# Encoder tail split into half-row pieces: the last layer's residual add, the final RMS norm, the final gain load and the output store

A Trainium2 kernel in raw Bass, reviewed for correctness before it was run.

## The reference

~~~python
import math
import jax, jax.numpy as jnp
from jax import lax
import numpy as np
D_MODEL = 1024
BATCH = 1
SEQ = 256
DEPTH = 2
GRID_W = 64
HEAD_DIM = 64
ATTN_HEADS = 8
ATTN_KV_HEADS = 2
ATTN_WIDTH = ATTN_HEADS * HEAD_DIM
KV_WIDTH = ATTN_KV_HEADS * HEAD_DIM
HY_HEADS = 4
HY_WIDTH = HY_HEADS * HEAD_DIM
HY_ORDER = 2
FN_GROUPS = 4
FN_WIDTH = FN_GROUPS * HEAD_DIM
D_MIX = ATTN_WIDTH + HY_WIDTH + FN_WIDTH
HY_PROJ = (HY_ORDER + 1) * HY_WIDTH
IN_COLS = ATTN_WIDTH + 2 * KV_WIDTH + HY_PROJ + FN_WIDTH
Q_BLOCK = 128
ROPE_THETA = 10000.0
SHORT_CONV = 3
HY_BANDS = 8
HY_POS_FEATS = 1 + 2 * HY_BANDS
HY_FILTER_WIDTH = 64
HY_FILTERS = HY_ORDER * 2 * HY_WIDTH
HY_FAST_DECAY_PCT = 0.3
HY_SLOW_DECAY_PCT = 1.5
HY_DECAY_TARGET = 1e-2
PEER_KEYS = 128
PEER_EXPERTS = PEER_KEYS * PEER_KEYS
PEER_HEADS = 8
PEER_DK = 256
PEER_TOPK = 16
PEER_TOKEN_BLOCK = 128
EPS = 1e-6
kernel_name = 'hybrid_attn_hyena_fnet_peer_encoder'
def rmsnorm(x, g):
    xf = x.astype(jnp.float32)
    y = xf * lax.rsqrt(jnp.mean(xf * xf, axis=-1, keepdims=True) + EPS)
    return (y * g.astype(jnp.float32)).astype(x.dtype)
def axial_rope_tables(L):
    rows_n = L // GRID_W
    row = jnp.repeat(jnp.arange(rows_n), GRID_W).astype(jnp.float32)
    col = jnp.tile(jnp.arange(GRID_W), rows_n).astype(jnp.float32)
    n_freq = HEAD_DIM // 4
    inv = ROPE_THETA ** (-jnp.arange(n_freq, dtype=jnp.float32) / n_freq)
    ang = jnp.stack([row[:, None] * inv, col[:, None] * inv], axis=1)
    return jnp.cos(ang), jnp.sin(ang)
def apply_axial_rope(x, cos, sin):
    B, L, H, _ = x.shape
    xr = x.astype(jnp.float32).reshape(B, L, H, 2, 2, HEAD_DIM // 4)
    c = cos[None, :, None]
    s = sin[None, :, None]
    x1, x2 = xr[..., 0, :], xr[..., 1, :]
    out = jnp.stack([x1 * c - x2 * s, x2 * c + x1 * s], axis=-2)
    return out.reshape(B, L, H, HEAD_DIM).astype(x.dtype)
def attention_group(q, k, v, q_g, k_g, cos, sin):
    B, L, _ = q.shape
    rep = ATTN_HEADS // ATTN_KV_HEADS
    q = apply_axial_rope(rmsnorm(q.reshape(B, L, ATTN_HEADS, HEAD_DIM), q_g), cos, sin)
    k = apply_axial_rope(rmsnorm(k.reshape(B, L, ATTN_KV_HEADS, HEAD_DIM), k_g), cos, sin)
    v = v.reshape(B, L, ATTN_KV_HEADS, HEAD_DIM)
    n_blk = L // Q_BLOCK
    qb = q.reshape(B, n_blk, Q_BLOCK, ATTN_KV_HEADS, rep, HEAD_DIM).transpose(1, 0, 2, 3, 4, 5)
    scale = HEAD_DIM ** -0.5
    def block(qi):
        s = jnp.einsum('bqgrd,bkgd->bgrqk', qi, k).astype(jnp.float32) * scale
        p = jax.nn.softmax(s, axis=-1).astype(v.dtype)
        return jnp.einsum('bgrqk,bkgd->bqgrd', p, v)
    out = lax.map(block, qb)
    return out.transpose(1, 0, 2, 3, 4, 5).reshape(B, L, ATTN_WIDTH)
def short_conv(u, w, b):
    L = u.shape[1]
    pad = SHORT_CONV // 2
    up = jnp.pad(u, ((0, 0), (pad, pad), (0, 0)))
    y = b
    for j in range(SHORT_CONV):
        y = y + up[:, j:j + L] * w[j]
    return y
def hyena_filter_spectra(L, w1, b1, f1, w2, b2, f2, w3):
    t = jnp.linspace(0.0, 1.0, L, dtype=jnp.float32)[:, None]
    bands = jnp.arange(1, HY_BANDS + 1, dtype=jnp.float32)
    ang = 2.0 * math.pi * t * bands
    z = jnp.concatenate([t, jnp.sin(ang), jnp.cos(ang)], axis=-1)
    h = jnp.sin(f1 * (z @ w1.astype(jnp.float32) + b1))
    h = jnp.sin(f2 * (h @ w2.astype(jnp.float32) + b2))
    h = (h @ w3.astype(jnp.float32)).reshape(L, HY_ORDER, 2, HY_WIDTH)
    rates = jnp.linspace(-math.log(HY_DECAY_TARGET) / HY_SLOW_DECAY_PCT,
                         -math.log(HY_DECAY_TARGET) / HY_FAST_DECAY_PCT, HY_WIDTH, dtype=jnp.float32)
    h = h * jnp.exp(-t[:, :, None, None] * rates)
    h = h * lax.rsqrt(jnp.sum(h * h, axis=(0, 2), keepdims=True) + EPS)
    fwd, bwd = h[:, :, 0], h[:, :, 1]
    k_full = jnp.concatenate([fwd, jnp.zeros_like(fwd[:1]), bwd[1:][::-1]], axis=0)
    return jnp.fft.rfft(k_full, n=2 * L, axis=0)
def long_conv(u, kf, bias):
    L = u.shape[1]
    uf = jnp.fft.rfft(u, n=2 * L, axis=1)
    y = jnp.fft.irfft(uf * kf[None], n=2 * L, axis=1)[:, :L]
    return y + u * bias
def hyena_group(proj, conv_w, conv_b, kf, bias):
    u = short_conv(proj, conv_w, conv_b).astype(jnp.float32)
    v, x1, x2 = jnp.split(u, HY_ORDER + 1, axis=-1)
    z = v
    for n, gate in enumerate((x1, x2)):
        z = gate * long_conv(z, kf[:, n], bias[n].astype(jnp.float32))
    return z
def fourier_group(u, w, b):
    B, L, _ = u.shape
    ug = u.astype(jnp.float32).reshape(B, L, FN_GROUPS, HEAD_DIM)
    f = jnp.fft.fft2(ug, axes=(1, 3), norm='ortho').real
    y = jnp.einsum('blgd,gde->blge', f, w.astype(jnp.float32)).reshape(B, L, FN_WIDTH)
    return y + b.astype(jnp.float32)
def peer(x, w_query, sub_keys, u_tab, v_tab):
    B, L, D = x.shape
    T = B * L
    xt = x.reshape(T, D)
    q = (xt @ w_query).reshape(T, PEER_HEADS, 2, PEER_DK // 2)
    s = jnp.einsum('thpd,phkd->thpk', q, sub_keys).astype(jnp.float32)
    s_top, i_top = lax.top_k(s, PEER_TOPK)
    cand = (s_top[:, :, 0, :, None] + s_top[:, :, 1, None, :]).reshape(T, PEER_HEADS, PEER_TOPK * PEER_TOPK)
    cand_idx = (i_top[:, :, 0, :, None] * PEER_KEYS + i_top[:, :, 1, None, :]).reshape(T, PEER_HEADS, PEER_TOPK * PEER_TOPK)
    best, pos = lax.top_k(cand, PEER_TOPK)
    idx = jnp.take_along_axis(cand_idx, pos, axis=-1)
    g = jax.nn.softmax(best, axis=-1)
    n_blk = T // PEER_TOKEN_BLOCK
    def block(args):
        xb, ib, gb = args
        ue = jnp.take(u_tab, ib, axis=0)
        a = jax.nn.gelu(jnp.einsum('thkd,td->thk', ue, xb).astype(jnp.float32), approximate=False)
        ve = jnp.take(v_tab, ib, axis=0)
        return jnp.einsum('thk,thkd->td', (gb * a).astype(ve.dtype), ve)
    out = lax.map(block, (xt.reshape(n_blk, PEER_TOKEN_BLOCK, D),
                          idx.reshape(n_blk, PEER_TOKEN_BLOCK, PEER_HEADS, PEER_TOPK),
                          g.reshape(n_blk, PEER_TOKEN_BLOCK, PEER_HEADS, PEER_TOPK)))
    return out.reshape(B, L, D).astype(x.dtype)
def setup_inputs(seed: int = 0) -> dict:
    key = jax.random.key(seed)
    ks = jax.random.split(key, 32)
    def nrm(k, shape, scale):
        return jax.random.normal(k, shape, jnp.float32) * scale
    def gain(k, shape):
        return 1.0 + 0.02 * jax.random.normal(k, shape, jnp.float32)
    return {
        'x': nrm(ks[0], (BATCH, SEQ, D_MODEL), 1.0),
        'norm1_g': gain(ks[1], (DEPTH, D_MODEL)),
        'w_in': nrm(ks[2], (DEPTH, D_MODEL, IN_COLS), D_MODEL ** -0.5),
        'q_norm_g': gain(ks[3], (DEPTH, HEAD_DIM)),
        'k_norm_g': gain(ks[4], (DEPTH, HEAD_DIM)),
        'hy_conv_w': nrm(ks[5], (DEPTH, SHORT_CONV, HY_PROJ), SHORT_CONV ** -0.5),
        'hy_conv_b': nrm(ks[6], (DEPTH, HY_PROJ), 0.02),
        'hy_w1': nrm(ks[7], (DEPTH, HY_POS_FEATS, HY_FILTER_WIDTH), HY_POS_FEATS ** -0.5),
        'hy_b1': nrm(ks[8], (DEPTH, HY_FILTER_WIDTH), 0.02),
        'hy_freq1': gain(ks[9], (DEPTH, HY_FILTER_WIDTH)),
        'hy_w2': nrm(ks[10], (DEPTH, HY_FILTER_WIDTH, HY_FILTER_WIDTH), HY_FILTER_WIDTH ** -0.5),
        'hy_b2': nrm(ks[11], (DEPTH, HY_FILTER_WIDTH), 0.02),
        'hy_freq2': gain(ks[12], (DEPTH, HY_FILTER_WIDTH)),
        'hy_w3': nrm(ks[13], (DEPTH, HY_FILTER_WIDTH, HY_FILTERS), HY_FILTER_WIDTH ** -0.5),
        'hy_bias': nrm(ks[14], (DEPTH, HY_ORDER, HY_WIDTH), 0.1),
        'fn_w': nrm(ks[15], (DEPTH, FN_GROUPS, HEAD_DIM, HEAD_DIM), HEAD_DIM ** -0.5),
        'fn_b': nrm(ks[16], (DEPTH, FN_WIDTH), 0.02),
        'mix_norm_g': gain(ks[17], (DEPTH, D_MIX)),
        'w_out': nrm(ks[18], (DEPTH, D_MIX, D_MODEL), D_MIX ** -0.5),
        'norm2_g': gain(ks[19], (DEPTH, D_MODEL)),
        'peer_w_query': nrm(ks[20], (DEPTH, D_MODEL, PEER_HEADS * PEER_DK), D_MODEL ** -0.5),
        'peer_sub_keys': nrm(ks[21], (DEPTH, 2, PEER_HEADS, PEER_KEYS, PEER_DK // 2), (PEER_DK // 2) ** -0.5),
        'peer_u': nrm(ks[22], (DEPTH, PEER_EXPERTS, D_MODEL), D_MODEL ** -0.5),
        'peer_v': nrm(ks[23], (DEPTH, PEER_EXPERTS, D_MODEL), PEER_HEADS ** -0.5),
        'final_g': gain(ks[24], (D_MODEL,)),
    }
def reference(x, norm1_g, w_in, q_norm_g, k_norm_g, hy_conv_w, hy_conv_b, hy_w1, hy_b1, hy_freq1,
              hy_w2, hy_b2, hy_freq2, hy_w3, hy_bias, fn_w, fn_b, mix_norm_g, w_out, norm2_g,
              peer_w_query, peer_sub_keys, peer_u, peer_v, final_g):
    L = x.shape[1]
    cos, sin = axial_rope_tables(L)
    o_k = ATTN_WIDTH
    o_v = o_k + KV_WIDTH
    o_h = o_v + KV_WIDTH
    o_f = o_h + HY_PROJ
    for l in range(DEPTH):
        h = rmsnorm(x, norm1_g[l])
        p = h @ w_in[l]
        a = attention_group(p[..., :o_k], p[..., o_k:o_v], p[..., o_v:o_h],
                            q_norm_g[l], k_norm_g[l], cos, sin)
        kf = hyena_filter_spectra(L, hy_w1[l], hy_b1[l], hy_freq1[l], hy_w2[l], hy_b2[l],
                                  hy_freq2[l], hy_w3[l])
        y = hyena_group(p[..., o_h:o_f], hy_conv_w[l], hy_conv_b[l], kf, hy_bias[l])
        f = fourier_group(p[..., o_f:], fn_w[l], fn_b[l])
        g = mix_norm_g[l]
        mixed = jnp.concatenate([
            rmsnorm(a, g[:ATTN_WIDTH]),
            rmsnorm(y.astype(x.dtype), g[ATTN_WIDTH:ATTN_WIDTH + HY_WIDTH]),
            rmsnorm(f.astype(x.dtype), g[ATTN_WIDTH + HY_WIDTH:]),
        ], axis=-1)
        x = x + mixed @ w_out[l]
        x = x + peer(rmsnorm(x, norm2_g[l]), peer_w_query[l], peer_sub_keys[l], peer_u[l], peer_v[l])
    return rmsnorm(x, final_g)
_drawn_inputs = setup_inputs
def setup_inputs(seed=0):
    import zlib
    import numpy as np
    out = dict(_drawn_inputs(seed))
    spreads = {}
    factors = {'hy_freq2': 2.676, 'final_g': 2.815}
    for name, (base, spread) in spreads.items():
        noise = np.random.default_rng([zlib.crc32(name.encode()), seed]).standard_normal(out[name].shape)
        drawn = base * np.exp(spread * noise) if base else spread * noise
        out[name] = __import__('jax').numpy.asarray(drawn.astype(out[name].dtype))
    for name, factor in factors.items():
        out[name] = (out[name] * factor).astype(out[name].dtype)
    return out
~~~

## The kernel before

This version passed the check below.

Parts that the change does not touch are left out, as marked.

~~~python
from contextlib import ExitStack
import concourse.bass as bass
from concourse import mybir
ALU = mybir.AluOpType
ACT = mybir.ActivationFunctionType
AX = mybir.AxisListType
F32 = mybir.dt.float32
F32R = mybir.dt.float32r
U32 = mybir.dt.uint32
P = 128
DEPTH = 2
SEQ = 256
D = 1024
TB = SEQ // P
DT = D // P
HEAD = 64
HEADS, KV_HEADS = 8, 2
A_W, KV_W, HY_W, FN_W = 512, 128, 256, 256
QKV = A_W + 2 * KV_W
CT = (3 * HY_W + FN_W) // P
IN_COLS = QKV + CT * P
PH, KEYS, TOPK = 8, 128, 16
HP = 2 * PH
PICKS = PH * TOPK
EPS = 1e-6
NEG = -3.0e38
INV_2PI = 0.15915494309189535
ROUND = 12582912.0
TWO_PI = (6.28125, 0.0019350051879882812, 3.019916050561733e-07)
SIN_MAX = 3.1415925
PV = {"g1": 0, "g2": 8, "gm": 16, "cw": 24, "cb": 42, "hb": 48, "fb": 52, "b1": 54, "f1": 55, "b2": 56, "f2": 57}
PV_N = 58
PM = {"w1": 0, "w2": 64, "w3": 128, "fw": 1152}
PM_N = 1408
KC = {"ident": 0, "iota": 128, "ones": 256, "cos": 384, "sin": 512, "neg_half": 640, "not_first": 641, "iota16": 642}
KC_N = 658
CF = {"z": 0, "decay": 256, "sin0": 768, "cosn": 1280, "bc": 1536, "bs": 1664}
CF_N = 1792
CD = {"cos": 0, "sin": 512, "icos": 1024, "isin": 1536, "fc": 2048, "fs": 2560}
CD_N = 3072
FILTER_C, FILTER_M = 0, 1792
DFT, GAIN_QK = 3200, 6272
LOADED_AHEAD = 6912
SINE, FILT, FILT_SQ, F_SUM, F_DIF, F_RN = 6912, 7936, 9984, 12032, 13056, 14080
PROBS_T, MIXED_SQ = 9984, 0
Y_SPEC, PROD = 8960, 19712
SPEC = 14592
ROPE_TAB = 17152
XN = 19712
PROBS = (6912, 7936, ROPE_TAB, ROPE_TAB + 1024)
P_QKV, P_T, FN_U = 21760, 23296, 24844
CONV, Z_T, ROPE, QN = 25356, 26892, 27404, 28684
Q_T, K_T, FN_P = 29964, 30988, 31500
QUERY_T = 0
UNIT_A = SPEC + 2048
SUBKEYS = SPEC
CAND, SCORES = 24576, 28672
B0, A0, O0, Q0, U0, V0, TILES = 0, 8, 16, 24, 40, 168, 296
OUT_ORDER = (6, 7, 0, 1, 2, 3, 4, 5)
EARLY = 40
GATE0, GROUPS = 48, 64
GATE1 = GATE0 + GROUPS
LO_POOL = 2 * (O0 + 8) + 2 * EARLY + 2 * GROUPS
LO_DVE = 2 * TILES - LO_POOL
UNIT_BANKS = (4, 6, 4, 6)
FNET_BANKS, ATTN_BANKS, HYENA_BANKS = ((4, 5), (6, 7)), ((1, 2), (3, 0)), ((4, 5), (6, 7))
FNET_SUMS, ATTN_SUMS, HYENA_SUMS = 7, 2, 7
PARAM_MATS, PARAM_PIECES, DFT_PIECES = 2, 5, 6
FOLLOWING = 1 + PARAM_PIECES + DFT_PIECES + 1
# ... lines 70 to 75 left out
def hybrid_encoder(nc, x_in, w_proj, sub_keys, tab_u, tab_v, pvec, pmat, gain_qk, kconst, cfilter,
                   cdft, final_g, out):
    with ExitStack() as ctx:
        def sb(name, shape, dt=F32):
            return ctx.enter_context(nc.sbuf_tensor(name, shape, dt))
        def sig(name, per_layer):
            return Signal(ctx.enter_context(nc.semaphore(name)), per_layer)
# ... lines 83 to 98 left out
        ps = ctx.enter_context(nc.psum_tensor("ps", [P, 8, 512], F32))
# ... lines 100 to 254 left out
        query_dve = sig("query_dve", 4)
        scores_ready = sig("scores_ready", 8)
        scores_act = sig("scores_act", 4)
        scores_dve = sig("scores_dve", 4)
        best_done = sig("best_done", 1)
        gate_exp = sig("gate_exp", 1)
        topk_done = sig("topk_done", 1)
        picksT_ready = sig("picksT_ready", 1)
        picksT_done = sig("picksT_done", 1)
        gelu_done = sig("gelu_done", 64)
        hot_i = sig("hot_i", 64)
        abs_done = sig("abs_done", GROUPS // 2)
        hot_j_act = sig("hot_j_act", GROUPS // 2)
        hot_j_dve = sig("hot_j_dve", GROUPS // 2)
        gates_ready = sig("gates_ready", 64)
        weighted = sig("weighted", 64)
        unit_set = sig("unit_set", 3)
        summed = sig("summed", (P - GATE0) // 2)
        gated = sig("gated", (P - GATE0) // 2)
        whi_done = sig("whi_done", 128)
        wlo_done = sig("wlo_done", 128)
        first_block = sig("first_block", 1)
        layer_done = sig("layer_done", TB)
        fin = sig("fin", 0)
        fg_in = sig("fg_in", 0)
        out_written = sig("out_written", 0)
        block = ctx.enter_context(nc.Block())
        def settled(eng):
            eng.drain()
        def half(buf, n, h, width=512):
            return buf[:, n % buf.shape[1], h * width:(h + 1) * width]
        def lo_count(n, h):
            if n < Q0:
                return lo_pool, 2 * n + h + 1
            return lo_dve, 2 * (n - Q0) + h + 1
        LO_E = 2 * Q0
        LO_G = 2 * Q0 + 2 * EARLY - 2 * GATE0
        LO_U = 2 * (U0 - Q0 - EARLY)
        LO_T = LO_U - 2 * GROUPS
        LO_V = 2 * (V0 - Q0 - EARLY) - 2 * GROUPS
        @block.sync
        def _(sp):
            def load_filter_inputs(layer):
                sp.dma_start(fc[:, 0:256], cfilter[:, 0:256]).then_inc(mlp_in.sem, 16)
                sp.dma_start(fm[:, 0:192], pmat[layer, :, 0:192]).then_inc(mlp_in.sem, 16)
# ... lines 300 to 339 left out
            for l in range(DEPTH):
# ... lines 341 to 374 left out
                with sp.Fori(EARLY // 4 + 1, GATE0 // 4 + 1) as i:
                    stream(i, tab_u, lo_dve, LO_U)
                with sp.Fori(GATE0 // 4 + 1, GATE1 // 4 + 1) as i:
                    stream(i, tab_u, lo_pool, LO_G)
                with sp.Fori(GATE1 // 4 + 1, 32) as i:
                    stream(i, tab_u, lo_dve, LO_T)
                with sp.Fori(0, 9) as i:
                    stream(i, tab_v, lo_dve, LO_V)
                for j in range(36, 52):
                    load_tile(j, tab_v, lo_dve, LO_V)
                    if j == 36:
                        sp.wait_ge(*at(whi_done, l, LOADED_AHEAD // SEQ + 1))
                        sp.wait_ge(*at(wlo_done, l, LOADED_AHEAD // SEQ + 1))
                    if following < DEPTH and j - 36 < FOLLOWING:
                        load_following(following, j - 36)
                with sp.Fori(13, 32) as i:
                    stream(i, tab_v, lo_dve, LO_V)
                if following < DEPTH:
                    for k in range(4):
                        sp.wait_ge(*at(lo_dve, l, LO_DVE + 2 * (k - 3)))
                        load_qkv(following, k)
            sp.wait_ge(*at(layer_done, DEPTH, TB))
            sp.dma_start(area(8192, D), final_g[:, :]).then_inc(fg_in.sem, 16)
            sp.wait_ge(fin.sem, 1)
            sp.dma_start(out.rearrange("(b p) d -> p b d", p=P), xn).then_inc(out_written.sem, 16)
            sp.wait_ge(out_written.sem, 16)
            sp.wait_ge(pv_in.sem, DEPTH * 16)
            sp.wait_ge(mlp_in.sem, DEPTH * 32)
            sp.wait_ge(params_in.sem, DEPTH * 16 * PARAM_PIECES)
            sp.wait_ge(dft_in.sem, DEPTH * 16 * DFT_PIECES)
            sp.wait_ge(gqk_in.sem, DEPTH * 16)
            for s in range(4):
                sp.wait_ge(raw_in[s].sem, DEPTH * raw_in[s].per_layer)
        @block.tensor
        def _(pe):
            mm, tr = nc.tensor.matmul, nc.tensor.transpose
            pe.wait_ge(const_in.sem, 16)
            for l in range(DEPTH):
                def in_halves(n, h):
                    signal, count = lo_count(n, h)
                    pe.wait_ge(*at(signal, l, count))
                def keep_clock(n, bank):
                    for _ in range(n):
                        mm(ps[:, bank, 0:P], ident, ident, start=True, stop=True)
                def filter_layer_1(m, bank):
                    pe.wait_ge(*at(mlp_in, m, 32))
                    mm(ps[0:64, bank, 0:256], fm[0:17, PM["w1"]:PM["w1"] + 64], fc[0:17, CF["z"]:CF["z"] + 256],
# ... lines 422 to 460 left out
                def channels(k):
                    for h in range(2):
                        in_halves(A0 + k, h)
                        for c in range(4 * h, 4 * h + 4):
# ... lines 465 to 470 left out
                            last = mm(bank, lo, x_hi[:, k, :], start=False, stop=(k == DT - 1), skip_group_check=True)
                        last.then_inc(half_used.sem, 1)
                def qkv(k):
                    pe.wait_ge(*at(h_hi, l, k + 1))
                    pe.wait_ge(*at(h_lo, l, k + 1))
                    for h in range(2):
                        in_halves(B0 + k, h)
                        hi, lo = half(tab_hi, B0 + k, h, 384), half(tab_lo, B0 + k, h, 384)
                        for b in range(TB):
# ... lines 480 to 483 left out
                            last = mm(bank, x_lo[:, k, tok], hi, start=False, stop=(k == DT - 1))
                        last.then_inc(half_used.sem, 1)
                if l == 0:
                    pe.wait_ge(*at(layer_done, l, TB))
                    filter_layer_1(l, 4)
                    keep_clock(8, 5)
# ... lines 490 to 514 left out
                else:
                    pe.wait_ge(*at(sumdif_done, l, 1))
                    pe.wait_ge(*at(f_root_done, l, 1))
                    pe.wait_ge(*at(dft_in, l, 16 * DFT_PIECES))
                    pe.wait_ge(*at(layer_done, l, 1))
                    for n in range(4):
                        if n == 2:
                            pe.wait_ge(*at(layer_done, l, TB))
                        filter_spectrum(n, 4 + n)
                    transpose_x(0, 0)
# ... lines 525 to 559 left out
                def hyena_forward(o):
                    pe.wait_ge(*at(zT_done, l, o + 1))
                    pe.wait_ge(*(at(y_spec_done, l, 1) if o else at(fn1_done, l, 2)))
                    for n, name in enumerate(("cos", "sin")):
                        for f in range(2):
# ... lines 565 to 633 left out
                def output_tile(n, banks, before=None):
# ... lines 635 to 638 left out
                    for h, b in order:
# ... lines 640 to 649 left out
                        if b == 1:
                            last.then_inc(half_used.sem, 1)
                        elif n == 7 and h == 1:
                            last.then_inc(out_first.sem, 1)
# ... lines 654 to 693 left out
                for n in range(16):
                    part, k = n // 8, n % 8
                    pe.wait_ge(*at(h_hi, l, DT + k + 1))
                    pe.wait_ge(*at(h_lo, l, DT + (DT if part else k + 1)))
                    for h in range(2):
                        in_halves(Q0 + n, h)
                        for c in range(4):
# ... lines 701 to 707 left out
                            last = mm(bank, lo, x_hi[:, k, :], start=False, stop=(k == DT - 1), skip_group_check=True)
                        last.then_inc(half_used.sem, 1)
                pe.wait_ge(*at(subk_in, l, 16))
                pe.wait_ge(*at(query_act, l, 4))
# ... lines 712 to 720 left out
                def u_tile(i, s, signal, offset):
                    j = i * 4 + s
                    bank = ps[:, s // 2, (s % 2) * 256:(s % 2) * 256 + 256]
                    for h in range(2):
                        pe.wait_ge(*at(signal, l, j * 2 + offset + h + 1))
                        for k in range(4):
# ... lines 727 to 730 left out
                            last = mm(bank, lo, x_hi[:, 4 * h + k, :], start=False, stop=(h + k == 4))
                        last.then_inc(half_used.sem, 1)
                def u_tile_joint(i, s, signal, offset):
                    j = i * 4 + s
                    for h in range(2):
                        pe.wait_ge(*at(signal, l, j * 2 + offset + h + 1))
                        for k in range(4):
# ... lines 738 to 741 left out
                            last = mm(ps[:, s, 0:256], lo, x_hi[:, 4 * h + k, :], start=False, stop=(h + k == 4),
                                      skip_group_check=True)
                        last.then_inc(half_used.sem, 1)
                def u_product(i, first, signal, offset):
                    for s in range(4):
# ... lines 747 to 790 left out
                def v_product(i, first, final):
                    for s in range(4):
                        j = i * 4 + s
                        pe.wait_ge(*at(wlo_done, l, j + 1))
                        last_tile = final and s == 3
                        order = [(h, b) for h in range(2) for b in range(TB)]
                        if last_tile:
                            order = [(h, b) for b in range(TB) for h in range(2)]
                        for h, b in order:
                            if b == 0:
                                pe.wait_ge(*at(lo_dve, l, j * 2 + LO_V + h + 1))
                            hi, lo = half(tab_hi, s, h), half(tab_lo, s, h)
                            tok = slice(b * P, (b + 1) * P)
                            bank = ps[:, 4 + 2 * b + h, :]
                            mm(bank, w_hi[:, s % 2, tok], lo, start=(first and s == 0), stop=False,
                               skip_group_check=True)
                            mm(bank, w_hi[:, s % 2, tok], hi, start=False, stop=False, skip_group_check=True)
                            last = mm(bank, w_lo[:, s % 2, tok], hi, start=False, stop=last_tile,
                                      skip_group_check=True)
                            if b == 1:
                                last.then_inc(half_used.sem, 1)
                            elif last_tile and h == 1:
                                last.then_inc(first_block.sem, 1)
                v_product(0, True, False)
                if l + 1 == DEPTH:
                    with pe.Fori(1, 31) as i:
                        v_product(i, False, False)
                else:
                    with pe.Fori(1, FILTER0) as i:
                        v_product(i, False, False)
                    for i in range(FILTER0, FILTER1):
                        if i == FILTER0:
                            pe.wait_ge(*at(gated, l, (P - GATE0) // 2))
                            filter_layer_1(l + 1, 0)
                        if i == FILTER0 + 2:
                            filter_layer_2(l + 1, 1)
                        if i == FILTER0 + 4:
                            filter_taps(l + 1, (0, 2))
                        if i == FILTER0 + 6:
                            filter_norm(l + 1, 0)
                            fnet_matrix(l + 1, 1)
                        v_product(i, False, False)
                    with pe.Fori(FILTER1, 31) as i:
# ... lines 834 to 836 left out
        def _(act):
            fn = nc.scalar.activation
            act.wait_ge(x_landed.sem, 16)
            for l in range(DEPTH):
                def upper(n, h, width=512):
                    if n >= 2:
                        act.wait_ge(*at(half_used, l, 2 * n - 2 if n in (A0, A0 + 1) else 2 * n + h - 3))
                    if h == 0:
                        act.wait_ge(*at(raw_in[n % 4], l, 16 * (n // 4 + 1)))
                    fn(half(tab_hi, n, h, width), half(raw, n, h, width), ACT.Copy).then_inc(hi_done.sem, 1)
                def square_sums():
                    for b in range(TB):
                        act.wait_ge(*at(layer_done, l, b + 1))
                        fn(x_lo[:, b * 4:(b + 1) * 4, :], x[:, b, :].rearrange("p (k t) -> p k t", k=4), ACT.Square,
                           accum_out=ss[:, b:b + 1]).then_inc(sq_sum.sem, 1)
                def transposed_upper(gain, ready, first):
                    for k in range(DT):
                        if k % 2 == 0:
                            act.wait_ge(*at(xT_ready, l, ready + k // 2 + 1))
                        fn(x_hi[:, k, :], ps[:, first + k // 2, (k % 2) * 256:(k % 2) * 256 + 256], ACT.Copy,
                           scale=par(gain, k)).then_inc(h_hi.sem, 1)
                square_sums()
                upper(0, 0, 384)
# ... lines 860 to 867 left out
                def filter_squares(m, b):
                    act.wait_ge(*at(filt_done, m, b + 1))
                    fn(filt_sq[:, b, :, :, :], filt[:, b, :, :, :], ACT.Square).then_inc(filt_sq_done.sem, 1)
                def filter_root(m, bank):
                    act.wait_ge(*at(f_norm_ready, m, 1))
                    fn(f_rn, ps[:, bank, :], ACT.Sqrt, bias=EPS).then_inc(f_root_done.sem, 1)
                for n in range(2, 8):
                    upper(n, 0, 384)
# ... lines 876 to 884 left out
                for n in (8, 9):
                    upper(n, 0)
                    upper(n, 1)
                act.wait_ge(*at(half_used, l, 2 * (B0 + DT)))
                for n, cols in enumerate((384, 256, 384, 256)):
                    start = (n // 2) * 640 + (n % 2) * 384
                    fn(rope[:, start:start + cols], ps[:, 4 + n, 0:cols], ACT.Square).then_inc(qk_sq.sem, 1)
                upper(10, 0)
                upper(10, 1)
                act.wait_ge(*at(qk_mean, l, 2))
                fn(r20, ss20, ACT.Sqrt, scale=1.0 / HEAD, bias=EPS).then_inc(qk_root.sem, 1)
                for n in (11, 12, 13):
                    upper(n, 0)
# ... lines 898 to 907 left out
                for g in range(3):
                    dst = (q_t[:, 0:2, :], q_t[:, 2:4, :], k_t)[g]
                    act.wait_ge(*at(qkT_ready, l, g + 1))
                    fn(dst, ps[:, 4 + g, :].rearrange("p (k t) -> p k t", k=2), ACT.Copy).then_inc(qkT_done.sem, 1)
                act.wait_ge(*at(half_used, l, 2 * (A0 + DT)))
                for g in range(3):
                    fn(p_t[:, 2 * g:2 * g + 2, 1:257], ps[:, g, :].rearrange("p (k t) -> p k t", k=2),
# ... lines 915 to 932 left out
                def attention_out(b):
                    act.wait_ge(*at(attn_ready, l, 2 * b + 2))
                    fn(mixed_sq[:, 0:4, b * P:(b + 1) * P], ps[:, 3, :].rearrange("p (k q) -> p k q", k=4),
                       ACT.Square).then_inc(attn_sq.sem, 1)
                    for k in range(4):
                        last = fn(x_hi[:, k, b * P:(b + 1) * P], ps[:, 3, k * P:(k + 1) * P], ACT.Copy,
# ... lines 939 to 965 left out
                last.then_inc(mix_hi.sem, 1)
                fn(mixed_sq[:, 6:8, :], fn_u, ACT.Square).then_inc(fnet_sq.sem, 1)
                probs_transposed(2)
                probs_transposed(3)
# ... lines 970 to 972 left out
                act.wait_ge(*at(hyena_done, l, 2))
                fn(mixed_sq[:, 4:6, :], conv[:, 0:2, :], ACT.Square).then_inc(hyena_sq.sem, 1)
                for q in range(2):
                    last = fn(x_hi[:, 4 + q, :], conv[:, q, :], ACT.Copy, scale=par("gm", 4 + q))
# ... lines 977 to 981 left out
                upper(Q0, 1)
                act.wait_ge(*at(half_used, l, 2 * Q0))
                for b in range(TB):
                    act.wait_ge(*at(out_added, l, 8 + 2 * b + 2))
                    fn(x_lo[:, b * 4:(b + 1) * 4, :], x[:, b, :].rearrange("p (k t) -> p k t", k=4), ACT.Square,
                       accum_out=ss[:, b:b + 1]).then_inc(sq_sum.sem, 1)
                    upper(Q0 + 1, b)
                transposed_upper("g2", 4, 4)
# ... lines 990 to 1004 left out
                def u_upper(i, s):
                    for h in range(2):
                        act.wait_ge(*at(half_used, l, i * 8 + 2 * (U0 + s) + h - 3))
                        if h == 0:
                            act.wait_ge(*at(raw_in[s], l, i * 16 + 16 * (U0 // 4 + 1)))
                        fn(half(tab_hi, s, h), half(raw, s, h), ACT.Copy).then_inc(hi_done.sem, 1)
                def gelu(n, bank):
                    act.wait_ge(*at(half_used, l, n * 4 + 2 * U0 + 4))
                    fn(work[:, bass.ds(2 * n, 2), :], ps[:, bank, :].rearrange("p (k t) -> p k t", k=2),
                       ACT.Gelu).then_inc(gelu_done.sem, 1)
# ... lines 1015 to 1043 left out
                def one_hot_j(i, s, first):
                    if not (first and s == 0):
                        act.wait_ge(*at(gates_ready, l, i * 4 + s - GATE0 - 1))
                    act.wait_ge(*at(abs_done, l, i * 2 + s // 2 - GATE0 // 2 + 1))
                    fn(onehot[:, 0, 1, :, :], dist_abs[:, :, :], ACT.Relu, scale=-1.0, bias=1.0).then_inc(hot_j_act.sem, 1)
                def gate_quad(i):
                    distances(i, 0, False)
# ... lines 1051 to 1080 left out
                def weight_upper(i, s):
                    fn(w_hi[:, s % 2, :], work[:, i * 4 + s, :], ACT.Copy).then_inc(whi_done.sem, 1)
                def v_quad(i, first=False):
                    for s in range(4):
                        for h in range(2):
                            act.wait_ge(*at(half_used, l, i * 8 + 2 * (V0 + s) + h - 3))
                            if h == 0:
                                act.wait_ge(*at(raw_in[s], l, i * 16 + 16 * (V0 // 4 + 1)))
# ... lines 1089 to 1092 left out
                            gelu_in_place(63, 1)
                v_quad(0, True)
                act.wait_ge(*at(gated, l, (P - GATE0) // 2))
                if l + 1 == DEPTH:
                    with act.Fori(1, 32) as i:
                        v_quad(i)
                else:
                    with act.Fori(1, FILTER0) as i:
                        v_quad(i)
                    for i in range(FILTER0, FILTER1):
                        v_quad(i)
                        if i in (FILTER0, FILTER0 + 2):
                            sine(l + 1, (i - FILTER0) // 2)
                        if i == FILTER0 + 4:
                            filter_squares(l + 1, 0)
                        if i == FILTER0 + 5:
                            filter_squares(l + 1, 1)
                        if i == FILTER0 + 6:
                            filter_root(l + 1, 0)
                    with act.Fori(FILTER1, 32) as i:
                        v_quad(i)
            act.wait_ge(*at(layer_done, DEPTH, TB))
            for b in range(TB):
                fn(x_lo[:, b * 4:(b + 1) * 4, :], x[:, b, :].rearrange("p (k t) -> p k t", k=4), ACT.Square,
                   accum_out=ss[:, b:b + 1]).then_inc(sq_sum.sem, 1)
        @block.gpsimd
        def _(pool):
            tt = nc.gpsimd.tensor_tensor
            pool.wait_ge(const_in.sem, 16)
            for l in range(DEPTH):
                def inverse_root(n, dst, src, width):
                    pool.wait_ge(*at(mean_sq, l, n))
                    tt(dst, src, neg_half.broadcast_to([P, width]), ALU.pow).then_inc(inv_root.sem, 1)
                def lower(n, h, width=512):
                    if n >= 2:
                        pool.wait_ge(*at(half_used, l, 2 * n - 2 if n in (A0, A0 + 1) else 2 * n + h - 3))
                    pool.wait_ge(*at(hi_done, l, 2 * n + h + 1))
                    tt(half(tab_lo, n, h, width), half(raw, n, h, width), half(tab_hi, n, h, width).bitcast(F32),
                       ALU.subtract).then_inc(lo_pool.sem, 1)
                pool.wait_ge(*at(layer_done, l, TB))
                inverse_root(1, rinv, ms, 2)
                def rope_tables(m, b, step):
                    gains = gqk.rearrange("p (h d) -> p h d", d=HEAD)
                    g5 = gqk.rearrange("p (h a e d) -> p h a e d", h=10, a=2, e=2)
                    if step == 2:
                        return tt(cos_g[:, b, :].rearrange("p (h d) -> p h d", d=HEAD), gains,
# ... lines 1139 to 1143 left out
                for n in range(B0, B0 + DT):
                    if l == 0 and n >= B0 + 2:
                        if n == B0 + 2:
                            pool.wait_ge(*at(gqk_in, l, 16))
                        last = rope_tables(l, (n - B0 - 2) // 3, (n - B0 - 2) % 3)
                        if n == B0 + 7:
# ... lines 1150 to 1166 left out
                def u_lower(i):
                    for s in range(4):
                        for h in range(2):
                            pool.wait_ge(*at(half_used, l, i * 8 + 2 * (U0 + s) + h - 3))
                            pool.wait_ge(*at(hi_done, l, i * 8 + 2 * (U0 + s) + h + 1))
                            tt(half(tab_lo, s, h), half(raw, s, h), half(tab_hi, s, h).bitcast(F32),
                               ALU.subtract).then_inc(lo_pool.sem, 1)
                def set_ones(start, end):
                    tt(area(start, P), ones, ones, ALU.mult)
                    return nc.gpsimd.memset(area(start + P, end - start - P), 1.0)
                pool.wait_ge(*at(xT_ready, l, 8))
                set_ones(UNIT_A, CAND).then_inc(unit_set.sem, 1)
                with pool.Fori(0, EARLY // 4) as i:
                    u_lower(i)
                pool.wait_ge(*at(topk_done, l, 1))
                set_ones(CAND, P * SEQ).then_inc(unit_set.sem, 1)
                nc.gpsimd.memset(area(GATE0 * SEQ, UNIT_A - GATE0 * SEQ), 1.0).then_inc(unit_set.sem, 1)
                with pool.Fori(GATE0 // 4, GATE1 // 4) as i:
                    u_lower(i)
                if l + 1 < DEPTH:
                    pool.wait_ge(*at(gqk_in, l + 1, 16))
                    pool.wait_ge(*at(whi_done, l, XN // SEQ))
                    pool.wait_ge(*at(wlo_done, l, XN // SEQ))
                    for b in range(TB):
                        for step in range(3):
                            last = rope_tables(l + 1, b, step)
                    last.then_inc(rope_tab_done.sem, 1)
            pool.wait_ge(mean_sq.sem, DEPTH * 5 + 1)
            tt(rinv, ms, neg_half.broadcast_to([P, 2]), ALU.pow).then_inc(inv_root.sem, 1)
        @block.vector
        def _(dve):
            v = nc.vector
            dve.wait_ge(x_landed.sem, 16)
            for b in range(TB):
                v.memset(small[:, 126 + b:127 + b], 0.0).then_inc(layer_done.sem, 1)
            dve.wait_ge(const_in.sem, 16)
            count = [0]
            for l in range(DEPTH):
                def link(ins):
                    count[0] += 1
                    ins.then_inc(dve_step.sem, 1)
                    dve.wait_ge(dve_step.sem, count[0])
                def norm_scale(n, between=None):
                    dve.wait_ge(*at(sq_sum, l, 2 * n + 2))
                    v.tensor_scalar(ms, ss, 1.0 / D, EPS, ALU.mult, ALU.add).then_inc(mean_sq.sem, 1)
                    if between:
                        between()
                    dve.wait_ge(*at(inv_root, l, (1, 5)[n]))
                    for b in range(TB):
                        v.tensor_scalar(xn[:, b, :], x[:, b, :], rinv[:, b:b + 1], None, ALU.mult)\
# ... lines 1217 to 1224 left out
                def sine_taken(m, n, bank):
                    dve.wait_ge(*at(mlp_ready, m, n + 1))
                    v.tensor_scalar(arg, ps[0:64, bank, 0:256], par(("b1", "b2")[n], rows=64),
                                    par(("f1", "f2")[n], rows=64), ALU.add, ALU.mult).then_inc(mlp_taken.sem, 1)
                    dve.wait_ge(*at(mlp_taken, m, n + 1))
                def sine_turns():
# ... lines 1231 to 1336 left out
                def softmax_scale(u):
# ... lines 1338 to 1340 left out
                    v.tensor_tensor(probs[u], probs[u],
                                    rrs[:, 4 * u:4 * u + 4].rearrange("p (s a) -> p s a", a=1)
                                    .broadcast_to([P, 4, 256]), ALU.mult).then_inc(probs_done.sem, 1)
                def probs_transposed(u):
                    dve.wait_ge(*at(pT_ready, l, u + 1))
# ... lines 1346 to 1356 left out
                def lower(n, h):
                    dve.wait_ge(*at(half_used, l, 2 * n + h - 3))
                    dve.wait_ge(*at(hi_done, l, 2 * n + h + 1))
                    v.tensor_tensor(half(tab_lo, n, h), half(raw, n, h), half(tab_hi, n, h).bitcast(F32),
                                    ALU.subtract).then_inc(lo_dve.sem, 1)
                def group_mean(n, g, width, bank):
                    dve.wait_ge(*at(group_ready, l, n))
                    v.tensor_scalar(ms6[:, 2 * g:2 * g + 2], ps[:, bank, 0:2], 1.0 / width, EPS, ALU.mult,
                                    ALU.add).then_inc(mean_sq.sem, 1)
                def add_group(n, g, banks):
                    dve.wait_ge(*(at(out_first, l, 1) if n == 2 else at(half_used, l, 2 * (O0 + (2, 6)[n]))))
# ... lines 1368 to 1511 left out
                def u_lower_half(i, s, h):
                    dve.wait_ge(*at(half_used, l, i * 8 + 2 * (U0 + s) + h - 3))
                    dve.wait_ge(*at(hi_done, l, i * 8 + 2 * (U0 + s) + h + 1))
                    v.tensor_tensor(half(tab_lo, s, h), half(raw, s, h), half(tab_hi, s, h).bitcast(F32),
# ... lines 1516 to 1534 left out
                def hot_columns(n):
                    v.tensor_tensor(onehot[:, 1, 1, :, :], iota_ps.rearrange("p (a c) -> p a c", a=1).broadcast_to([P, 4, P]),
                                    picks[:, 1, bass.ds(n * 4, 4)].rearrange("p (t a) -> p t a", a=1)
                                    .broadcast_to([P, 4, P]), ALU.is_equal).then_inc(hot_j_dve.sem, 1)
                def weigh_group(n, bank):
                    dve.wait_ge(*at(gates_ready, l, n + 1))
# ... lines 1541 to 1543 left out
                def sum_pair(n, bank):
                    dve.wait_ge(*at(half_used, l, n * 4 + 2 * U0 + 4))
                    v.tensor_reduce(sums[:, bank, :, :],
                                    ps[:, 2 * bank:2 * bank + 2, :].rearrange("p k (a t) -> p k t a", a=2),
                                    AX.X, ALU.add).then_inc(summed.sem, 1)
                def gate_pair(n, bank, groups):
                    dve.wait_ge(*at(gelu_done, l, n + 1))
# ... lines 1551 to 1593 left out
                def v_lower(i, s, h):
                    dve.wait_ge(*at(half_used, l, i * 8 + 2 * (V0 + s) + h - 3))
                    dve.wait_ge(*at(hi_done, l, i * 8 + 2 * (V0 + s) + h + 1))
                    v.tensor_tensor(half(tab_lo, s, h), half(raw, s, h), half(tab_hi, s, h).bitcast(F32),
# ... lines 1598 to 1627 left out
                def v_quad(i, first=False, beside=None):
                    for s in range(4):
                        v_lower(i, s, 0)
                        v_lower(i, s, 1)
                        dve.wait_ge(*at(whi_done, l, i * 4 + s + 1))
                        v.tensor_tensor(w_lo[:, s % 2, :], work[:, i * 4 + s, :], w_hi[:, s % 2, :].bitcast(F32),
                                        ALU.subtract).then_inc(wlo_done.sem, 1)
                        if beside:
                            beside(i, s)
                        if first and s == 1:
                            sum_pair(63, 1)
                        if first and s == 3:
                            gate_pair(63, 1, GROUPS)
                dve.wait_ge(*at(weighted, l, GROUPS))
                v_quad(0, True)
                settled(dve)
                if l + 1 == DEPTH:
                    with dve.Fori(1, 32) as i:
                        v_quad(i)
                else:
                    with dve.Fori(1, FILTER0) as i:
                        v_quad(i)
                    for i in range(FILTER0, FILTER1):
                        v_quad(i, beside=following_filter)
                    settled(dve)
                    with dve.Fori(FILTER1, 32) as i:
                        v_quad(i)
                dve.wait_ge(*at(first_block, l, 1))
                for b in range(TB):
                    if b == 1:
                        dve.wait_ge(*at(half_used, l, 2 * TILES))
                    v.tensor_tensor(x[:, b, :], ps[:, 4 + 2 * b:6 + 2 * b, :].rearrange("p k n -> p (k n)"), x[:, b, :],
                                    ALU.add).then_inc(layer_done.sem, 1)
                dve.wait_ge(*at(layer_done, l, 2 * TB))
            dve.wait_ge(sq_sum.sem, DEPTH * 4 + 2)
            v.tensor_scalar(ms, ss, 1.0 / D, EPS, ALU.mult, ALU.add).then_inc(mean_sq.sem, 1)
            dve.wait_ge(inv_root.sem, DEPTH * 5 + 1)
            dve.wait_ge(fg_in.sem, 16)
            for b in range(TB):
                last = v.scalar_tensor_tensor(xn[:, b, :], x[:, b, :], rinv[:, b:b + 1], area(8192, D), ALU.mult,
                                              ALU.mult)
            last.then_inc(fin.sem, 1)
def constants():
    import numpy as np
    f32 = np.float32
    kc = np.zeros((P, KC_N), f32)
    kc[:, KC["ident"]:KC["ident"] + P] = np.eye(P)
    kc[:, KC["iota"]:KC["iota"] + P] = np.arange(P)
    kc[:, KC["ones"]:KC["ones"] + P] = 1.0
    row = np.repeat(np.arange(SEQ // 64), 64).astype(f32)
    col = np.tile(np.arange(64), SEQ // 64).astype(f32)
    inv = (f32(10000.0) ** (-np.arange(16, dtype=f32) / f32(16))).astype(f32)
    ang = np.stack([row[:, None] * inv, col[:, None] * inv], axis=1)
    cos = np.stack([np.cos(ang), np.cos(ang)], axis=2).reshape(TB, P, 64)
    sin = np.stack([-np.sin(ang), np.sin(ang)], axis=2).reshape(TB, P, 64)
    kc[:, KC["cos"]:KC["cos"] + 128] = cos.transpose(1, 0, 2).reshape(P, 128)
    kc[:, KC["sin"]:KC["sin"] + 128] = sin.transpose(1, 0, 2).reshape(P, 128)
    kc[:, KC["neg_half"]] = -0.5
    kc[:, KC["not_first"]] = 1.0
    kc[0, KC["not_first"]] = 0.0
    kc[:, KC["iota16"]:KC["iota16"] + 16] = np.arange(16)
    def tiles(m):
        return m.reshape(TB, P, -1).transpose(1, 0, 2).reshape(P, -1)
# ... lines 1691 to 1722 left out
def layouts(i):
# ... lines 1724 to 1745 left out
    gqk = np.concatenate([np.tile(a["q_norm_g"], (1, 8)), np.tile(a["k_norm_g"], (1, 2))], axis=1)
# ... lines 1747 to 1758 left out
def kernel(**inputs):
# ... lines 1760 to 1763 left out
    args = [nc.dram_tensor(name, v.shape, mybir.dt.from_np(v.dtype), kind="ExternalInput").ap()
            for name, v in arrays.items()]
    out = nc.dram_tensor("out", (SEQ, D), F32, kind="ExternalOutput").ap()
# ... lines 1767 to 1770 left out
~~~

## The change

The tail after the last expert layer used to run as whole phases: two residual adds, two squares, one mean, one root, two scalings and one store. The change cuts it into four pieces of 512 columns, each released as soon as its PSUM bank is complete, so that DVE, ACT, Pool and the output DMAs overlap. The mean's 1/D moves into the Square as `scale=D ** -0.5`, and the two half sums are joined with EPS in one DVE instruction per token block. The final gain is loaded earlier, once the work tiles it overwrites have been consumed.

~~~diff
--- before.py
+++ after.py
@@ -272,10 +272,14 @@
         summed = sig("summed", (P - GATE0) // 2)
         gated = sig("gated", (P - GATE0) // 2)
         whi_done = sig("whi_done", 128)
         wlo_done = sig("wlo_done", 128)
-        first_block = sig("first_block", 1)
+        first_block = sig("first_block", 2)
         layer_done = sig("layer_done", TB)
+        last_added = sig("last_added", 0)
+        last_sq = sig("last_sq", 0)
+        last_mean = sig("last_mean", 0)
+        last_root = sig("last_root", 0)
         fin = sig("fin", 0)
         fg_in = sig("fg_in", 0)
         out_written = sig("out_written", 0)
         block = ctx.enter_context(nc.Block())
@@ -392,13 +396,17 @@
                 if following < DEPTH:
                     for k in range(4):
                         sp.wait_ge(*at(lo_dve, l, LO_DVE + 2 * (k - 3)))
                         load_qkv(following, k)
-            sp.wait_ge(*at(layer_done, DEPTH, TB))
+            sp.wait_ge(*at(whi_done, DEPTH - 1, (8192 + D) // SEQ))
+            sp.wait_ge(*at(wlo_done, DEPTH - 1, (8192 + D) // SEQ))
             sp.dma_start(area(8192, D), final_g[:, :]).then_inc(fg_in.sem, 16)
-            sp.wait_ge(fin.sem, 1)
-            sp.dma_start(out.rearrange("(b p) d -> p b d", p=P), xn).then_inc(out_written.sem, 16)
-            sp.wait_ge(out_written.sem, 16)
+            for b in range(TB):
+                for h in range(2):
+                    col = slice(h * 512, (h + 1) * 512)
+                    sp.wait_ge(fin.sem, 2 * b + h + 1)
+                    sp.dma_start(out[b * P:(b + 1) * P, col], xn[:, b, col]).then_inc(out_written.sem, 16)
+            sp.wait_ge(out_written.sem, 64)
             sp.wait_ge(pv_in.sem, DEPTH * 16)
             sp.wait_ge(mlp_in.sem, DEPTH * 32)
             sp.wait_ge(params_in.sem, DEPTH * 16 * PARAM_PIECES)
             sp.wait_ge(dft_in.sem, DEPTH * 16 * DFT_PIECES)
@@ -808,9 +816,9 @@
                             last = mm(bank, w_lo[:, s % 2, tok], hi, start=False, stop=last_tile,
                                       skip_group_check=True)
                             if b == 1:
                                 last.then_inc(half_used.sem, 1)
-                            elif last_tile and h == 1:
+                            elif last_tile:
                                 last.then_inc(first_block.sem, 1)
                 v_product(0, True, False)
                 if l + 1 == DEPTH:
                     with pe.Fori(1, 31) as i:
@@ -1110,12 +1118,13 @@
                         if i == FILTER0 + 6:
                             filter_root(l + 1, 0)
                     with act.Fori(FILTER1, 32) as i:
                         v_quad(i)
-            act.wait_ge(*at(layer_done, DEPTH, TB))
-            for b in range(TB):
-                fn(x_lo[:, b * 4:(b + 1) * 4, :], x[:, b, :].rearrange("p (k t) -> p k t", k=4), ACT.Square,
-                   accum_out=ss[:, b:b + 1]).then_inc(sq_sum.sem, 1)
+            for n in range(2 * TB):
+                act.wait_ge(last_added.sem, n + 1)
+                fn(x_lo[:, 2 * n:2 * n + 2, :], x[:, n // 2, (n % 2) * 512:(n % 2 + 1) * 512]
+                   .rearrange("p (k t) -> p k t", k=2), ACT.Square, scale=D ** -0.5,
+                   accum_out=ss20[:, n:n + 1]).then_inc(last_sq.sem, 1)
         @block.gpsimd
         def _(pool):
             tt = nc.gpsimd.tensor_tensor
             pool.wait_ge(const_in.sem, 16)
@@ -1190,10 +1199,11 @@
                     for b in range(TB):
                         for step in range(3):
                             last = rope_tables(l + 1, b, step)
                     last.then_inc(rope_tab_done.sem, 1)
-            pool.wait_ge(mean_sq.sem, DEPTH * 5 + 1)
-            tt(rinv, ms, neg_half.broadcast_to([P, 2]), ALU.pow).then_inc(inv_root.sem, 1)
+            for b in range(TB):
+                pool.wait_ge(last_mean.sem, b + 1)
+                tt(rinv[:, b:b + 1], ms[:, b:b + 1], neg_half, ALU.pow).then_inc(last_root.sem, 1)
         @block.vector
         def _(dve):
             v = nc.vector
             dve.wait_ge(x_landed.sem, 16)
@@ -1651,23 +1661,39 @@
                         v_quad(i, beside=following_filter)
                     settled(dve)
                     with dve.Fori(FILTER1, 32) as i:
                         v_quad(i)
-                dve.wait_ge(*at(first_block, l, 1))
-                for b in range(TB):
-                    if b == 1:
-                        dve.wait_ge(*at(half_used, l, 2 * TILES))
-                    v.tensor_tensor(x[:, b, :], ps[:, 4 + 2 * b:6 + 2 * b, :].rearrange("p k n -> p (k n)"), x[:, b, :],
-                                    ALU.add).then_inc(layer_done.sem, 1)
-                dve.wait_ge(*at(layer_done, l, 2 * TB))
-            dve.wait_ge(sq_sum.sem, DEPTH * 4 + 2)
-            v.tensor_scalar(ms, ss, 1.0 / D, EPS, ALU.mult, ALU.add).then_inc(mean_sq.sem, 1)
-            dve.wait_ge(inv_root.sem, DEPTH * 5 + 1)
+                if l + 1 < DEPTH:
+                    dve.wait_ge(*at(first_block, l, 2))
+                    for b in range(TB):
+                        if b == 1:
+                            dve.wait_ge(*at(half_used, l, 2 * TILES))
+                        v.tensor_tensor(x[:, b, :], ps[:, 4 + 2 * b:6 + 2 * b, :].rearrange("p k n -> p (k n)"),
+                                        x[:, b, :], ALU.add).then_inc(layer_done.sem, 1)
+                    dve.wait_ge(*at(layer_done, l, 2 * TB))
+            for b in range(TB):
+                for h in range(2):
+                    col = slice(h * 512, (h + 1) * 512)
+                    dve.wait_ge(*(at(half_used, DEPTH - 1, 2 * TILES - 1 + h) if b else at(first_block, DEPTH - 1, h + 1)))
+                    v.tensor_tensor(x[:, b, col], ps[:, 4 + 2 * b + h, :], x[:, b, col], ALU.add)\
+                        .then_inc(last_added.sem, 1)
+            def last_average(b):
+                dve.wait_ge(last_sq.sem, 2 * b + 2)
+                v.scalar_tensor_tensor(ms[:, b:b + 1], ss20[:, 2 * b:2 * b + 1], EPS, ss20[:, 2 * b + 1:2 * b + 2],
+                                       ALU.add, ALU.add).then_inc(last_mean.sem, 1)
+            def last_scale(b, h):
+                col = slice(h * 512, (h + 1) * 512)
+                dve.wait_ge(last_root.sem, b + 1)
+                v.scalar_tensor_tensor(xn[:, b, col], x[:, b, col], rinv[:, b:b + 1],
+                                       workf[:, 8192 + h * 512:8192 + (h + 1) * 512], ALU.mult, ALU.mult)\
+                    .then_inc(fin.sem, 1)
+            last_average(0)
             dve.wait_ge(fg_in.sem, 16)
-            for b in range(TB):
-                last = v.scalar_tensor_tensor(xn[:, b, :], x[:, b, :], rinv[:, b:b + 1], area(8192, D), ALU.mult,
-                                              ALU.mult)
-            last.then_inc(fin.sem, 1)
+            last_scale(0, 0)
+            last_average(1)
+            last_scale(0, 1)
+            last_scale(1, 0)
+            last_scale(1, 1)
 def constants():
     import numpy as np
     f32 = np.float32
     kc = np.zeros((P, KC_N), f32)
~~~

## The check

The check is the build for the chip, then a run in the instruction-level simulator with its race detector on. The run must end, and the outputs must be finite and agree with the reference within bounds. The ways it can end:

A. it passes
B. a data race: two accesses to the same memory (SBUF, PSUM or DRAM) that nothing orders, a PSUM bank conflict among them
C. a semaphore race: a wait that different increments can meet, or an increment or clear that is not ordered with a wait and can change what the wait sees
D. deadlock or hang: instructions wait on each other for ever, whether the build finds the cycle, the simulator stops, or the run times out
E. NaN or inf turns up in an output or on the way
F. wrong values: finite, but they differ from the reference by more than the check allows
G. a read of memory that was never written or still holds another tile's data, or an access out of bounds
H. the build refuses the kernel: no space, an operand or instruction that the hardware rules do not allow, or a check of the builder such as low-precision accumulation
I. the chip stops the program with an error

## The review, before the run

**PSUM banks 4 to 7.** In the final tile the order is (h0,b0), (h1,b0), (h0,b1), (h1,b1).
- With `elif last_tile:` the two b=0 groups each increment `first_block`, so each layer gives 2, matching `sig("first_block", 2)`. Layer 0 waits for 2. Layer 1 waits for 3 before reading bank 4 and 4 before reading bank 5.
- For b=1, `half_used` is incremented per half. `2 * TILES - 1 + h` gives 591 for bank 6 and 592 for bank 7, plus the layer base.
- DVE therefore reads only a bank whose last matmul has completed, while PE writes a higher bank. All increments come from PE in program order.

**x.** DVE adds into `x[:, b, col]` and increments `last_added`. ACT waits for `n + 1` with n = 2b+h, the same order. ACT reads one half while DVE writes a disjoint half. When DVE reads x again in `last_scale`, the chain `last_added` → `last_sq` → `last_mean` → `last_root` has closed the same-engine dependency, which replaces the old wait on `layer_done`.

**x_lo as the square's dump.** `x_lo[:, 2n:2n+2, :]` is 512 elements and matches the rearranged source. PE's last x_lo reads are in the u products, before `first_block`. This write now overlaps PE's remaining matmuls on `w_hi`, `w_lo` and the table halves. The old `square_sums` already wrote the lower half of x_lo after the first block only, so that overlap is not new. The upper half is new at n=2, after 591. It would matter only if the weight buffers shared storage with x_lo, and nothing shown suggests that.

**ss20.** Its earlier use is the q/k norm, where `fn(r20, ss20, ACT.Sqrt, ...)` reads it on ACT, long before. The accumulator output overwrites, as the repeated unzeroed use of `ss` shows. DVE waits for `last_sq` 2 or 4 before reading columns 2b and 2b+1.

**ms and rinv.** Each block has its own column. DVE had already waited on `inv_root` from layer 1's second norm, so the earlier Pool read of ms is ordered. Pool writes `rinv[:, 1]` while DVE may read `rinv[:, 0]`; the bytes differ. `neg_half` is one column wide, since it used to be broadcast along the width.

**Final gain in work.** Columns 8192 to 9216 are tiles 32 to 35, and `(8192 + D) // SEQ` is 36. Both readers, ACT's `weight_upper` and DVE's `w_lo` subtraction, have then completed through tile 35. Gate multiplication and gelu on those tiles precede them. The following-layer filter code does not run in the last layer. DVE waits for `fg_in` 16.

**xn.** It occupies 19712 to 21760, which is tiles 77 to 84. DVE has waited for every `whi_done` and made every `w_lo` before writing it.

**Output.** `fin` rises in the order (0,0), (0,1), (1,0), (1,1), matching SP's `2 * b + h + 1`. Each DMA reads a finished half; the four DRAM regions are disjoint. Four increments of 16 reach the wait for 64.

**Old counters.** The removed increments on `sq_sum`, `mean_sq`, `inv_root` and last-layer `layer_done` lose their visible waiters too. The remaining `layer_done` waits use layers 0 and 1, covered by the two memsets and layer 0's two adds.

**Deadlock.** All four adds precede `last_average(0)`, so ACT can reach `last_sq` 4 without any later DVE work. SP's gain load depends only on tiles already consumed. No cycle exists.

**Numerics.** The scale is exactly 1/32, so each square carries 1/1024. `(s0 + EPS) + s1` is mean plus EPS, and the power is -0.5.

**Build.** Four more semaphores are added against the 256 on the core, of which some are reserved. `workf` is defined outside the shown lines, as `area` presumably uses it. An immediate in `scalar_tensor_tensor` is an ordinary scalar operand.

The place deserving least trust is the early x_lo write at n=2 together with the reuse of ss20, because the allocations are not shown.

Chances: A 0.90, B 0.04, C 0.01, D 0.01, E 0.005, F 0.01, G 0.005, H 0.015, I 0.005.

Forecast: A

## The result

The version passed the check. It also gave the right result on a Trainium2 chip.

## Which parts matter

Each of these was run through the same check:

- the change without its part at lines 396 to 400 (from `sp.wait_ge(*at(layer_done, DEPTH, TB))`) of the kernel before: deadlocked ("DeadlockException: Deadlock detected! / simulate(): machine quiescent with 6 timeline(s) still parked — deadlock: /   core 0 I-1037: parked on SemWait { wait: SyncWait { sync_type: semaphore, id: 198, ant_name: Some("layer_done"), wait_mode: sem_ge_imm, wait_value: Some(6), wait_reg: None }, receive_overhead_ns: 0 }")
- the change without its part at lines 1114 to 1117 (from `act.wait_ge(*at(layer_done, DEPTH, TB))`) of the kernel before: deadlocked ("DeadlockException: Deadlock detected! / simulate(): machine quiescent with 12 timeline(s) still parked — deadlock: /   core 0 I-1040: parked on SemWait { wait: SyncWait { sync_type: semaphore, id: 203, ant_name: Some("fin"), wait_mode: sem_ge_imm, wait_value: Some(1), wait_reg: None }, receive_overhead_ns: 0 }")
- the change without its part at lines 1655 to 1669 (from `dve.wait_ge(*at(first_block, l, 1))`) of the kernel before: failed with a data race ("PsumBankConflict: PSUM bank conflict (core 0): DVE READ(ps) and the earlier PE WRITE(ps) both use PSUM bank 5, partitions 0-31, and nothing orders them: the earlier instruction is PE instruction #5274 and engine DVE is only synchronized with PE instructions through #5271. Two engines may not access one 2048-byte PSUM bank within the same 32-partition quadrant at the same time, reads included and whether or not their bytes overlap (here partitions 0-127 on PE and 0-127 on DVE): the bank is one single-ported RAM per partition and the hardware does not arbi")

## Why

The change moves the tail from phase-wide counters to half-row counters. It holds because each new wait counts the increments up to the last access it depends on.

**PSUM banks.** In the last tile PE's order is (h0,b0), (h1,b0), (h0,b1), (h1,b1), into banks 4, 5, 6 and 7 (`bank = ps[:, 4 + 2 * b + h, :]`). `elif last_tile:` now increments `first_block` after each b=0 group, twice a layer, and `sig("first_block", 2)` agrees.
- Layer 0 still adds both banks in one instruction, so it waits for 2.
- The last layer adds per bank, on `at(first_block, DEPTH - 1, h + 1)` and then on `2 * TILES - 1 + h`, which is 591 and 592 within the layer. The b=1 groups give those two increments.

The run with the old DVE tail decides how close this is. The old wait `at(first_block, l, 1)` is met after the first half only, and nothing then orders the add's read of bank 5 after PE's writes to it. The report names bank 5, PE instruction #5274, and a DVE synchronised only through #5271. That gap of three fits the three matmuls of one (h, b) group.

**`layer_done`.** It now receives two memset increments and, because of `if l + 1 < DEPTH:`, layer 0's two adds: four in all. The printed wait value 6 for `at(layer_done, DEPTH, TB)` fits layer times `per_layer` plus count, so 6 never arrives.
- With the old SP part, SP finishes its layer loop and parks at that wait, before the `final_g` load. Nothing later in any stream raises `layer_done`. DVE, after its four adds and `last_average(0)`, then has no `fg_in` to pass on. The report prints SP's wait.
- With the old ACT part, ACT waits for the same 6 ahead of its squares and would raise `sq_sum`, not `last_sq`. DVE, past its four adds, waits in `last_average(0)` for `last_sq` 2, ahead of its first `fin`. SP's `fin` wait of 1 is the one printed.

**`x`, `ms`, `rinv`.** ACT squares a half after `last_added` n + 1. DVE reads `x` again only through `last_sq`, `last_mean` and `last_root`, each counted by block. That chain replaces the removed `layer_done` wait.

**Gain in the work tiles.** Columns 8192 to 9216 are tiles 32 to 35. SP waits for 36 of both `whi_done` and `wlo_done`, so both readers are finished. SP's earlier `stream(i, tab_v, lo_dve, LO_V)` calls may already order it after tile 35; their body is left out, so whether a smaller count would still be safe is not shown (not run).

**Store.** DVE raises `fin` in the order (0,0), (0,1), (1,0), (1,1), which is SP's `2 * b + h + 1`. The four DMAs are only waited on together, at 64, the one value that means all have landed.

**Numbers.** `D ** -0.5` is exactly 1/32, so the squares sum to the mean, and `(s0 + EPS) + s1` completes it.

**A slip that would break it.** With `sig("first_block", 1)` kept, layer 1's first wait would be 2, already met by layer 0, and DVE could read bank 4 too early (not run).

**Not settled.** The runs replace whole engine parts. None isolates the 591/592 waits, the 36, the `fin` order or the `ss20` reuse; those rest on the code and on the full run passing. No time is shown.

## On a chip

This version did give the right result on a Trainium2 chip. One chip run does not show every relative timing: the PSUM page of the Trainium skill says that two engines on one bank and quadrant at once are not arbitrated but raise an error, and that a colliding read mostly gets wrong data, so the per-bank waits must hold by counting. Whether the split saves time on the chip rests on nothing shown.

## The review in hindsight

The forecast was right. The deciding step was the bank count: "With `elif last_tile:` the two b=0 groups each increment `first_block`", followed by 3 and 4 for layer 1 and 591 and 592 for the b=1 banks. The run with the old DVE tail failed on exactly that point, a DVE read of bank 5 that nothing orders with PE's write.

The paragraph on old counters also held. It limited the remaining `layer_done` waits to layers 0 and 1, and the deadlocked run with the old SP part shows what one leftover wait for 6 would have done. The run with the old ACT part has the same wait, but it also never raises `last_sq`, so it does not isolate it.

The review put least trust in the early `x_lo` write and the `ss20` reuse. The full run passed with both, though no run isolates them. One weakness is real: `x_lo` was closed with "nothing shown suggests that", an absence of evidence, where the review closed many other points by counting.

## What to carry to other kernels

When a phase is cut into pieces, recount every signal whose increments moved: its size per layer, each wait on it in every layer, and the waits left in other engines. Here one old wait left on `layer_done` deadlocked the kernel, and one old count on `first_block` became a PSUM bank conflict. For a signal that one engine raises once per bank in order, check that each wait is at the count of the last bank the reading instruction touches. If one instruction reads two banks, it needs the count of both.
